# A change to a kernel

A Trainium2 kernel in Tile. Each change is traced through the code before it is run; then its result is given, and at the end why.

## The inputs

From the reference program:

~~~python
D_MODEL = 1024
BATCH = 1
SEQ = 512
DEPTH = 1
PLE_DIM = 256
MLA_HEADS = 8
QK_NOPE_DIM = 64
QK_ROPE_DIM = 32
V_HEAD_DIM = 64
Q_LORA_RANK = 384
KV_LORA_RANK = 256
ROPE_THETA = 10000.0
Q_BLOCK = 128
CONV_CHANNELS = 512
CONV_WIDTH = 31
MLA_WIDTH = MLA_HEADS * V_HEAD_DIM
D_MIX = MLA_WIDTH + CONV_CHANNELS
IN_PROJ_DIM = Q_LORA_RANK + KV_LORA_RANK + QK_ROPE_DIM + 2 * CONV_CHANNELS
D_FF = 2816
FFN_CONV_WIDTH = 3
NORM_EPS = 1e-6
DEPTH_2 = 2
N_A_LAYERS = DEPTH_2 // 2
N_B_LAYERS = DEPTH_2 - N_A_LAYERS
N_HEADS = 16
HEAD_DIM = 64
N_KV_GROUPS = 4
HEADS_PER_GROUP = N_HEADS // N_KV_GROUPS
D_FF_2 = 4 * D_MODEL
CONV_WIDTH_2 = 3
CMP_BLOCK = 32
CMP_STRIDE = 16
SEL_BLOCK = 64
SEL_TOP_N = 16
WINDOW = 512
PHI_HIDDEN = 256
N_BUCKETS = 32
MAX_DISTANCE = 128
EPS = 1e-6
NEG_INF = -1e30
FORCED_SCORE = 1e9
_drawn_inputs = setup_inputs
def setup_inputs(seed=0):
    out = dict(first_inputs(seed))
    for name, value in second_inputs(seed + 1).items():
        if name != "x":
            out[name + "_2"] = value
    return out
def setup_inputs(seed=0):
    import zlib
    import numpy as np
    out = dict(_drawn_inputs(seed))
    spreads = {}
    factors = {'g_q_a': 4.992,
     'g_kv_a': 3.269,
     'conv_b': 8.456,
     'conv_ln_b': 18.153,
     'ffn_dw_b': 8.0,
     'g_ple': 2.901,
     'kv_norm_2': 4.213,
     'cmp_pe_k_2': 8.0,
     'cmp_pe_v_2': 4.277,
     'conv_ln_g': 2.925}
    for name, (base, spread) in spreads.items():
        noise = np.random.default_rng([zlib.crc32(name.encode()), seed]).standard_normal(out[name].shape)
        drawn = base * np.exp(spread * noise) if base else spread * noise
        out[name] = __import__('jax').numpy.asarray(drawn.astype(out[name].dtype))
    for name, factor in factors.items():
        out[name] = (out[name] * factor).astype(out[name].dtype)
    return out
~~~

## The kernel

This version passes the check below. Parts that the changes do not touch are left out, as marked.

~~~python
import math
import numpy as np
import concourse.bass as bass
from concourse import mybir
FT = mybir.dt.float32
FR = mybir.dt.float32r
I32 = mybir.dt.int32
OP = mybir.AluOpType
AF = mybir.ActivationFunctionType
PSUM = bass.MemoryType.PSUM
T = 512
D = 1024
KT = D // 128
MH = 8
NH = 16
DFF1 = 2816
FT1 = DFF1 // 128
DFF2 = 4096
EPS = 1e-6
BIG = 1.0e30
CW = 31
ALL = slice(0, T)
HALVES = (slice(0, T // 2), slice(T // 2, T))
CHUNKS = ((0, 3), (3, 5), (5, 7), (7, 8))
_NEXT = [[("q", 0), ("q", 1)], [("k",)], [("v",)], []]
def _with_out(c):
    return [*_NEXT[:2], _NEXT[2] + [("p", c, 0, 4)], _NEXT[3] + [("p", c, 4, 8)]]
TASKS = [*_NEXT, *_with_out(0), *_with_out(1), [], [], [("p", 2, 0, 2)], [("p", 2, 2, 8)]]
PLACE = (2, 0, 0, 0) * 3 + (0, 0, 0, 0)
SPREAD = (0, 0, 8, 16, 24, 30, 30, 30, 30)
_COLS = [("g_mix_pre", 8), ("g_q_a", 3), ("g_kv_a", 2), ("conv_w", 4 * CW), ("conv_b", 4),
# ... lines 32 to 41 left out
NCOL = _n
def _vec(v):
    return np.asarray(v).reshape(-1, 128).T
def _units(w):
    w = np.asarray(w)
    k, m = w.shape
    return np.ascontiguousarray(
        w.reshape(k // 128, 128, m // 128, 128).transpose(2, 1, 0, 3).reshape(m // 128, 128, k))
def _unit(w):
    w = np.asarray(w)
    k, m = w.shape
    return np.ascontiguousarray(w.reshape(k // 128, 128, m).transpose(1, 0, 2).reshape(128, -1))
def _blocks(w):
    w = np.asarray(w)
    m = w.shape[1]
    a = w.reshape(4, 2, 128, m // 256, 2, 128).transpose(3, 4, 1, 2, 0, 5).reshape(m // 256, 2, 2, 128, 512)
    b = [a[:, i, j] for i, j in ((0, 0), (0, 1), (1, 1), (0, 0), (1, 0), (1, 0), (1, 1))]
    return np.ascontiguousarray(np.concatenate(b, 2))
def _buckets():
    dist = np.arange(T, dtype=np.int32)
    logd = np.log(np.maximum(dist, 1).astype(np.float32) / np.float32(16))
    large = 16 + (logd / np.float32(math.log(128 / 16)) * np.float32(16)).astype(np.int32)
    return np.where(dist < 16, dist, np.minimum(large, 31))
def _rope_consts():
    inv = np.float32(10000.0) ** (-np.arange(0, 32, 2, dtype=np.float32) / np.float32(32))
    r = np.zeros((128, 3), np.float32)
    for d in range(32):
        r[d] = (inv[d % 16], math.pi / 2, 1.0)
        r[32 + d] = (inv[d % 16], 0.0, -1.0 if d < 16 else 1.0)
    return r
def _pack(I):
    f = np.float32
    A = {}
# ... lines 75 to 78 left out
    rep = np.zeros((64, 128), f)
# ... lines 80 to 177 left out
def _body(tc, A, out):
    nc = tc.nc
    V, S, P, G = nc.vector, nc.scalar, nc.tensor, nc.gpsimd
    gp = tc.alloc_tile_pool(name="gp", bufs=1, reuse_waits="tile")
    wp = tc.alloc_tile_pool(name="wp", bufs=2, reuse_waits="tile")
    sp = tc.alloc_tile_pool(name="sp", bufs=2, reuse_waits="tile")
# ... lines 184 to 186 left out
    def psum_phase(name, **n):
        if ps[0] is not None:
            ps[0].release()
        ps[0] = tc.alloc_tile_pool(name=name, bufs=1, space=PSUM, reuse_waits="tile") if n else None
        banks.clear()
        banks.update(n)
    def pool(name, bufs=1, right=False):
        return tc.alloc_tile_pool(name=name, bufs=bufs, reuse_waits="tile",
                                  side="right" if right else "left")
    def temp_phase(name, right=True, at=None, **n):
        tp[:] = [at or pool(name, right=right), n]
    def scratch(tag):
        return tp[0].tile([128, T], FT, name=tag, bufs=tp[1][tag])
    def bank(tag):
        return ps[0].tile([128, T], FT, name=tag, bufs=banks[tag])
    x = [gp.tile([128, T], FT, name=f"x{k}") for k in range(KT)]
    cols = gp.tile([128, NCOL], FT, name="cols")
    nc.sync.dma_start(cols[:, :8], A["cols"][:, :8])
    nc.sync.dma_start(x[0], A["x"][0])
    ones = gp.tile([128, 1], FT, name="ones")
    V.memset(ones, 1.0)
    mhalf = gp.tile([128, 4], FT, name="mhalf")
    V.memset(mhalf, -0.5)
    warm = gp.tile([128, 4], FT, name="warm")
    S.activation(warm, mhalf, AF.Square)
    def col(name, i):
        c = _COL0[name] + i
        return cols[:, c:c + 1]
    def unit(src, gain=None, eng=V, pl=None, size=1024, bufs=(2, 2), dst=None, chunks=1):
        n = src.shape[-1]
        pl = pl or wp
        raw = pl.tile([128, size], FT, name="raw", bufs=bufs[0])[:, :n]
        for i in range(chunks):
            a = slice(i * n // chunks, (i + 1) * n // chunks)
            nc.sync.dma_start(raw[:, a], src[:, a])
        if gain is not None:
            r3 = raw.rearrange("p (k c) -> p k c", k=KT)
            c0 = _COL0[gain]
            G.tensor_tensor(r3, r3, cols[:, c0:c0 + KT, None].to_broadcast([128, KT, n // KT]), op=OP.mult)
        hi, lo = dst or (pl.tile([128, size], FR, name=w, bufs=bufs[1])[:, :n] for w in ("whi", "wlo"))
        for i in range(chunks):
            a = slice(i * n // chunks, (i + 1) * n // chunks)
            S.copy(hi[:, a], raw[:, a])
            eng.tensor_tensor(lo[:, a], raw[:, a], hi[:, a], op=OP.subtract)
        return hi, lo
    def split(src, h, l, scale=None, eng=None):
        if scale is None:
            S.copy(h, src)
            (eng or V).tensor_tensor(l, src, h, op=OP.subtract)
        else:
            S.activation(h, src, AF.Copy, scale=scale)
            V.scalar_tensor_tensor(l, src, scale, h, op0=OP.mult, op1=OP.subtract)
        return h, l
    def split_in(pl, tag, src, scale=None, bufs=None, eng=None):
        h = pl.tile([128, T], FR, name=tag + "h", bufs=bufs)
        l = pl.tile([128, T], FR, name=tag + "l", bufs=bufs)
        return split(src, h, l, scale, eng)
    def mm(acc, u, acts, m=128, c0=0, cols_=128, first=True, last=True, ts=None):
        hi, lo = u
        n = len(acts)
        if ts is not None:
            acc, acts = acc[:, ts], [(h[:, ts], l[:, ts]) for h, l in acts]
        for k, (h, l) in enumerate(acts):
            s = slice(k * cols_ + c0, k * cols_ + c0 + m)
            P.matmul(acc, hi[:, s], h, start=first and k == 0, stop=False)
            P.matmul(acc, hi[:, s], l, start=False, stop=False)
            P.matmul(acc, lo[:, s], h, start=False, stop=last and k == n - 1)
    def gemms(us, acts):
        accs = [bank("mm") for _ in us]
        return accs, [lambda a=a, u=u, ts=ts: mm(a, u, acts, ts=ts) for ts in HALVES for a, u in zip(accs, us)]
    def gemm(src, acts, u=None, tag="mm"):
        acc = bank(tag)
        mm(acc, u or unit(src), acts)
        return acc
    B11, B12, B21, B22, T1, T3, T2, T4 = range(8)
    def pair_sums(k, gain, pl, tpl):
        b, s = [pl.tile([128, 1024], FT, name=f"y{p}").rearrange("p (a t) -> p a t", a=4) for p in "hl"]
        for i in range(2):
            S.activation(b[:, 2 * i:2 * i + 2], x[k + i].rearrange("p (a t) -> p a t", a=2), AF.Copy,
                         scale=col(gain, k + i))
        V.tensor_tensor(s[:, 0], b[:, B11], b[:, B12], op=OP.subtract)
        V.tensor_tensor(s[:, 1], b[:, B22], b[:, B12], op=OP.subtract)
        V.scalar_tensor_tensor(s[:, 2], s[:, 0], -1.0, b[:, B22], op0=OP.mult, op1=OP.subtract)
        V.scalar_tensor_tensor(s[:, 3], s[:, 2], -1.0, b[:, B21], op0=OP.mult, op1=OP.subtract)
        return split(s, *(tpl.tile([128, 4, T // 2], FR, name=f"xt{k}{p}") for p in "hl"))
    def slots(tiles, sums):
        return [[p[:, ts] for p in t] for t in tiles for ts in HALVES] + [[p[:, i] for p in sums] for i in range(4)]
    def pair_units(src, pl):
        a, s = [wp.tile([128, 1024], FT, name="raw", bufs=2) for _ in range(2)]
        z = pl.tile([128, 512], FT, name="zraw")
        nc.sync.dma_start(s, src[:, 1024:2048])
        nc.gpsimd.dma_start(s, src[:, 2048:3072], accum_op=OP.add)
        nc.sync.dma_start(a, src[:, :1024])
        nc.sync.dma_start(z, src[:, 3072:])
        ua, us = [split(r, *(wp.tile([128, 1024], FR, name=w, bufs=2) for w in ("whi", "wlo"))) for r in (a, s)]
        uz = split(z, *(pl.tile([128, 512], FR, name=f"z{p}") for p in "hl"))
        uy = [pl.tile([128, 1024], FR, name=f"y{p}") for p in "hl"]
        a = a[:, 512:]
        V.tensor_tensor(z, s[:, 512:], z, op=OP.add)
        split(z, *(p[:, :512] for p in uy))
        V.tensor_tensor(a, z, a, op=OP.add)
        split(a, *(p[:, 512:] for p in uy))
        return ua, us, uy, uz
    def fast_pair(us, xps, pl, fill):
        ua, us_, uy, uz = us
        H = T // 2
        y1 = bank("y1")[:, :H]
        y4 = bank("mm")[:, :H]
        y2 = bank("mm")[:, :H]
        def prod(acc, u, c0, slot, first):
            hi, lo = u
            for j, xp in enumerate(xps):
                h, l = xp[slot]
                s = slice(c0 + 128 * j, c0 + 128 * j + 128)
                P.matmul(acc, hi[:, s], h, start=first and j == 0, stop=False, skip_group_check=True)
                P.matmul(acc, hi[:, s], l, start=False, stop=False, skip_group_check=True)
                P.matmul(acc, lo[:, s], h, start=False, stop=j == 3, skip_group_check=True)
        def copy(acc):
            t = pl.tile([128, H], FT, name="yc", bufs=4)
            S.copy(t, acc)
            return t
        prod(y1, ua, 0, B11, True)
        p1 = copy(y1)
        prod(y4, us_, 0, T1, True)
        p5 = copy(y4)
        prod(y2, ua, 512, B21, True)
        t1 = tmp()
        V.tensor_tensor(t1[:, :H], y2, p1, op=OP.add)
        prod(y1, uy, 0, T2, False)
        u2 = copy(y1)
        prod(y4, uy, 512, B22, False)
        V.tensor_tensor(t1[:, H:], y4, u2, op=OP.add)
        yield t1
        fill()
        prod(y1, us_, 512, T3, False)
        t2 = tmp()
        V.tensor_tensor(t2[:, H:], y1, p5, op=OP.add)
        fill()
        prod(y1, uz, 0, T4, False)
        S.copy(t2[:, :H], y1)
        yield t2
        fill()
        fill()
    class SumSq:
        def __init__(self, n, fast=False, whole=False):
            self.n, self.k, self.sum, self.last, self.fast = n, [0, 0], None, [None, None], fast
            self.whole = whole
        def add(self, src, ts=ALL):
            hs = [i for i in range(2) if ts in (ALL, HALVES[i])]
            k = self.k[hs[0]]
            if k == 0:
                self.sum = self.sum or scratch("ssq")
                S.activation(self.sum[:, ts], src[:, ts], AF.Square)
            else:
                s = scratch("sq")
                S.activation(s[:, ts], src[:, ts], AF.Square)
                if k < self.n - 1 or self.whole:
                    a = self.sum[:, ts]
                    (V if k >= self.n - 2 or self.fast else G).tensor_tensor(a, a, s[:, ts], op=OP.add)
                else:
                    for i in hs:
                        self.last[i] = s
            for i in hs:
                self.k[i] += 1
        def rstd(self, scale=None, ts=ALL):
            p = bank("t")
            b0, n = ts.start // 128, (ts.stop - ts.start) // 128
            for i in range(n):
                b = b0 + i
                tiles = [self.sum] if self.whole else [self.sum, self.last[b // 2]]
                for j, a in enumerate(tiles):
                    P.matmul(p[:, i:i + 1], a[:, b * 128:(b + 1) * 128], ones, start=j == 0, stop=a is tiles[-1])
            mv = sp.tile([128, 4], FT, name="mv")[:, :n]
            if scale is None:
                V.tensor_scalar(mv, p[:, :n], 1.0 / (128 * self.n), EPS, op0=OP.mult, op1=OP.add)
            else:
                scale = scale[:, b0:b0 + n]
                V.scalar_tensor_tensor(mv, p[:, :n], 1.0 / (128 * self.n), scale, op0=OP.mult, op1=OP.mult)
                V.tensor_tensor(mv, mv, scale, op=OP.mult)
                V.tensor_scalar(mv, mv, EPS, None, op0=OP.add)
            y = sp.tile([128, 4], FT, name="y")[:, :n]
            G.tensor_tensor(y, mv, mhalf[:, :n], op=OP.pow)
            a = sp.tile([128, 4], FT, name="a")[:, :n]
            V.tensor_tensor(a, mv, y, op=OP.mult)
            V.tensor_tensor(a, a, y, op=OP.mult)
            V.tensor_scalar(a, a, -0.5, 1.5, op0=OP.mult, op1=OP.add)
            r = sp.tile([128, 4], FT, name="r", bufs=4)[:, :n]
            V.tensor_tensor(r, y, a, op=OP.mult)
            if scale is not None:
                V.tensor_tensor(r, r, scale, op=OP.mult)
            return r
    def rows(c, p=None, ts=ALL):
        p = p or bank("t")
        for i in range((ts.stop - ts.start) // 128):
            a = ts.start + i * 128
            P.transpose(p[:, a:a + 128], c[:, i:i + 1].to_broadcast([128, 128]), ident)
        return p
    def row_tile(c, square=False):
        r = sp.tile([128, T], FT, name="R", bufs=2)
        S.activation(r, rows(c), AF.Square if square else AF.Copy)
        return r
    def rms(tiles, square=False):
        s = SumSq(len(tiles), whole=True)
        for t in tiles:
            s.add(t)
        c = s.rstd()
        return c, row_tile(c, square)
    def tmp():
        return scratch("tmp")
    def softmax(pl, passes, tab, gate, bufs):
        nm = pl.tile([128, 4], FT, name="nm", bufs=bufs)
        rs = pl.tile([128, 4], FT, name="rs", bufs=bufs)
        c = pl.tile([128, 4], FT, name="cf", bufs=bufs)
        w = [None] * 4
        pw = pl.tile([128, 1280], FT, name="pw", bufs=bufs)
# ... lines 402 to 423 left out
    def weigh(pl, w, vst, o, first, last):
        segs = ((0,), (1,), (2, 3)) if first else ((2, 3), (1,), (0,))
        for js in segs:
# ... lines 427 to 434 left out
            h = pl.tile([128, T], FR, name="pth", bufs=3)
            l = pl.tile([128, T], FR, name="ptl", bufs=3)
# ... lines 437 to 442 left out
    def fold(pl, o, dst, par, ts=ALL, copy=S.copy):
        t = pl.tile([128, T], FT, name="fold", bufs=1)
        a, b = (slice(0, 64), slice(64, 128)) if par == 0 else (slice(64, 128), slice(0, 64))
        copy(t[a, ts], o[b, ts])
        V.tensor_tensor(dst[a, ts], o[a, ts], t[a, ts], op=OP.add)
    def post_norm(src, F, gain, xg, scale=None, ts=ALL):
        for k in range(KT):
            t = tmp()[:, ts]
            V.scalar_tensor_tensor(t, src[k][:, ts], col(gain, k), F[:, ts], op0=OP.mult, op1=OP.mult)
            xk = x[k][:, ts]
            (V if k < 4 else G).tensor_tensor(xk, xk, t, op=OP.add)
            split(xk, xg[k][0][:, ts], xg[k][1][:, ts], scale and col(scale, k))
    def parts(pl, n, bufs=None):
        return [[pl.tile([128, T], FR, name=(f"xg{p}" if bufs else f"xg{k}{p}"), bufs=bufs) for p in "hl"]
                for k in range(n)]
    psum_phase("ps0", mm=6, t=2)
    mx = pool("mx")
    qa = [[mx.tile([128, T], FR, name=f"qa{c}{p}") for p in "hl"] for c in range(3)]
    kva = [[mx.tile([128, T], FR, name=f"kva{c}{p}") for p in "hl"] for c in range(2)]
    temp_phase("tp1", right=False, tmp=3, ssq=2, sq=3)
    cp = [mx.tile([128, CW - 1 + T], FT, name=f"cp{c}") for c in range(4)]
    rope = [mx.tile([128, T], FT, name=f"rope{par}") for par in range(2)]
    G.memset(rope[0][:64], 1.0)
    G.memset(rope[1][64:], 1.0)
    for c in range(4):
        G.memset(cp[c][:, :CW - 1], 0.0)
    xgp = pool("xg1", right=True)
    first = [unit(A["w_in"][0], chunks=2)]
    xg = []
    s1 = SumSq(KT, fast=True)
    for k in range(KT):
        if k > 0:
# ... lines 475 to 477 left out
        if k == 2:
            first.append(unit(A["w_in"][1]))
        h, l = (xgp.tile([128, T], FR, name=f"xg{k}{p}") for p in "hl")
        begin = S.activation(h, x[k], AF.Copy, scale=col("g_mix_pre", k))
        V.scalar_tensor_tensor(l, x[k], col("g_mix_pre", k), h, op0=OP.mult, op1=OP.subtract)
        xg.append((h, l))
    with tc.issue_after(begin.ins):
        for k in range(KT):
            s1.add(x[k])
    ident = gp.tile([128, 128], FT, name="ident")
    nc.sync.dma_start(ident, A["ident"])
    r1 = s1.rstd()
    R1 = row_tile(r1)
    mask = gp.tile([128, T], FT, name="mask")
    nc.sync.dma_start(mask, A["mask"])
    conv_y = [None] * 4
    def conv_taps(c, ks=range(CW - 1)):
        with tc.high_priority(offset=-5000):
            for k in ks:
                w = col("conv_w", c * CW + k)
                if c % 2 == 0:
                    t = mx.tile([128, T], FT, name="tap", bufs=2)
                    S.activation(t, cp[c][:, k:k + T], AF.Copy, scale=w)
                    G.tensor_tensor(conv_y[c], conv_y[c], t, op=OP.add)
                else:
                    V.scalar_tensor_tensor(conv_y[c], cp[c][:, k:k + T], w, conv_y[c], op0=OP.mult, op1=OP.add)
    def conv_in(c):
        pg = gemm(A["w_in"][2 * c], xg, first.pop(0) if first else None)
        pa = gemm(A["w_in"][2 * c + 1], xg, first.pop(0) if first else None)
        gt = tmp()
        V.tensor_tensor(gt, pg, R1, op=OP.mult)
        S.activation(gt, gt, AF.Sigmoid)
        V.tensor_tensor(gt, gt, R1, op=OP.mult)
        V.tensor_tensor(cp[c][:, CW - 1:], pa, gt, op=OP.mult)
        conv_y[c] = mx.tile([128, T], FT, name=f"cy{c}")
        S.activation(conv_y[c], cp[c][:, CW - 1:], AF.Identity, bias=col("conv_b", c),
                     scale=col("conv_w", c * CW + CW - 1))
# ... lines 515 to 518 left out
    posi = xgp.tile([64, T], I32, name="posi")
    nc.sync.dma_start(posi, bass.AP(tensor=A["pos"].tensor, offset=A["pos"].offset, ap=[[0, 64], [1, T]]))
    posf = xgp.tile([64, T], FT, name="posf")
    V.tensor_copy(posf, posi)
    rep = gp.tile([64, 128], FT, name="rep")
    nc.sync.dma_start(rep, A["rep"])
    MAGIC = 12582912.0
    C1 = 6.28125
# ... lines 527 to 529 left out
    n = xgp.tile([64, T], FT, name="rn")
# ... lines 531 to 537 left out
    V.tensor_scalar(tb, tb, ph, None, op0=OP.add)
    V.tensor_scalar(tb, tb, 3.1415925, -3.1415925, op0=OP.min, op1=OP.max)
    S.activation(tb, tb, AF.Sin)
    V.tensor_scalar(tb, tb, sg, None, op0=OP.mult)
    S.copy(rope[0][64:], tb)
    sk = SumSq(2)
    for c in range(2):
        acc = gemm(A["w_in"][8 + c], xg)
        sk.add(acc)
        split(acc, *kva[c], col("g_kv_a", c))
    ukr = unit(A["w_kr"])
    acc = bank("mm")
    mm(acc[:64], ukr, xg, m=64, cols_=64)
    kt_ = xgp.tile([64, T], FT, name="kr")
    V.tensor_tensor(kt_, acc[:64], rope[1][:64], op=OP.mult)
    V.tensor_tensor(kt_, kt_, R1[:64], op=OP.mult)
    prep = bank("mm")
    P.matmul(prep, rep, kt_, start=True, stop=True)
    krr = split_in(mx, "krr", prep)
    sq_ = SumSq(3)
    for c in range(3):
        acc = gemm(A["w_in"][10 + c], xg)
        sq_.add(acc)
        split(acc, *qa[c], col("g_q_a", c))
    ck = sk.rstd(r1)
    Fk = row_tile(ck)
    cq = sq_.rstd(r1)
    Fq = row_tile(cq)
    for par in range(2):
        V.scalar_tensor_tensor(rope[par], rope[par], -rope_sc, Fq, op0=OP.mult, op1=OP.mult)
# ... lines 568 to 570 left out
    psum_phase("ps1", mm=3, s=2, t=2, o=1)
    at = pool("at1", right=True)
    ukb = unit(A["w_kb"], dst=[at.tile([128, 1024], FR, name=f"ukb{p}") for p in "hl"])
    uvb = unit(A["w_vb"])
    vt = at.tile([128, 4, MH // 2, 192], FT, name="vt")
    G.memset(vt[:, :, :, 64:128], 0.0)
    for i in range(4):
        acc = bank("mm")
# ... lines 579 to 587 left out
    def weigh1(w, vst, o, par):
        for js in ((0,), (1,), (2, 3)):
# ... lines 590 to 592 left out
            for j in js:
                seg.append((j, n))
                for i in range(j, 4):
                    P.transpose(t[:, n:n + 128], w[i][:, 128 * j:128 * j + 128], ident)
                    n += 128
            p = at.tile([128, T], FT, name="pt", bufs=3)
            S.copy(p[:, :n], t[:, :n])
            for j, a in seg:
                P.matmul(o[:, 128 * j:], vst(j), p[:, a:a + 128 * (4 - j)], start=par == 0 and j == 0,
                         stop=par == 1 and j == 3)
    cs = []
    def conv_norm(part):
        if part == 0:
# ... lines 606 to 610 left out
            for i in range(4):
                P.matmul(p[:, i:i + 1], s12[:, i * 128:(i + 1) * 128], ones, start=True, stop=True)
            mu = sp.tile([128, 4], FT, name="mu")
            V.tensor_scalar(mu, p[:, :4], 1.0 / 512, None, op0=OP.mult)
            MU = tmp()
# ... lines 616 to 619 left out
        else:
            RL = tmp()
            S.copy(RL, rows(ss.rstd()))
            for c in range(4):
                V.tensor_tensor(conv_y[c], conv_y[c], RL, op=OP.mult)
                S.activation(conv_y[c], conv_y[c], AF.Silu, scale=col("conv_ln_g", c), bias=col("conv_ln_b", c))
                h = mx.tile([128, T], FR, name=f"cs{c}")
                l = mx.tile([128, CW - 1 + T], FR, name=f"cp{c}")
                cs.append(split(conv_y[c], h, l[:, :T]))
    ss = SumSq(4, whole=True)
    o1 = []
    accs = {}
    def start_out(m):
        with tc.high_priority(offset=-300):
            accs[m] = bank("mm")
            mm(accs[m], unit(A["w_o"][m][:, :384]), o1[:3], last=False)
    for hp in range(MH // 2):
        acc = bank("mm")
        mm(acc, ukb, kva, c0=128 * hp, cols_=512)
        ka = {}
        kf = at.tile([128, T], FT, name="kf", bufs=1)
        V.tensor_tensor(kf, acc, Fk, op=OP.mult)
        for par in range(2):
            a = slice(0, 64) if par == 0 else slice(64, 128)
            b = slice(64, 128) if par == 0 else slice(0, 64)
            kh = at.tile([128, T], FR, name="kh", bufs=4)
            kl = at.tile([128, T], FR, name="kl", bufs=4)
            split(kf[a], kh[a], kl[a], eng=G if hp else V)
            nc.sync.dma_start(kh[b].bitcast(FT), krr[0][b].bitcast(FT))
            nc.sync.dma_start(kl[b].bitcast(FT), krr[1][b].bitcast(FT))
            ka[par] = (kh, kl)
        o = bank("o")
        for par in range(2):
# ... lines 653 to 658 left out
            qf = at.tile([128, T], FT, name="qf", bufs=1)
            begin = V.tensor_tensor(qf, acc, tq[par], op=OP.mult)
            qh = at.tile([128, T], FR, name="qh", bufs=2)
            ql = at.tile([128, T], FR, name="ql", bufs=2)
# ... lines 663 to 676 left out
        accs[m] = bank("s")
# ... lines 678 to 680 left out
    e = [ep.tile([128, T], FT, name=f"e{k}") for k in range(KT)]
# ... lines 682 to 684 left out
    mix = [cv.tile([128, T], FT, name=f"mix{m}") for m in range(KT)]
    sm = SumSq(8)
    def mixed(m, acc, ts=ALL):
        S.copy(mix[m][:, ts], acc[:, ts])
        sm.add(mix[m], ts)
# ... lines 690 to 692 left out
    def halves_of(u):
        return [[w[:, 512 * i:512 * i + 512] for w in u] for i in range(2)]
# ... lines 695 to 698 left out
        accs[m] = bank(tag)
    F = []
    for ts, ms in zip(HALVES, ((4, 5, 6, 7), (6, 7, 4, 5))):
# ... lines 702 to 709 left out
    for k in range(2):
        t = cv.tile([128, T], FT, name="pin", bufs=2)
# ... lines 712 to 714 left out
    def embed(ms, pl):
        for m in ms:
            u = [pl.tile([128, 256], FR, name=f"up{p}", bufs=2) for p in "hl"]
            S.copy(e[m], gemm(None, pt, unit(A["w_ple_proj"][m], dst=u)))
    u0 = [unit(A[w][0]) for w in ("w_gate", "w_up")]
# ... lines 720 to 724 left out
    xg = parts(xgp, KT, 9)
# ... lines 726 to 728 left out
    u1 = [unit(A[w][1], dst=[up.tile([128, 1024], FR, name=f"{w}{p}") for p in "hl"], eng=G)
          for w in ("w_gate", "w_up")]
    acc0, steps = gemms(u0 + u1[:1], xg)
    F = rows(r, None, HALVES[1])
# ... lines 733 to 736 left out
    ahead = [acc0[:2], acc0[2:]]
# ... lines 738 to 740 left out
    dn = [ff.tile([128, T], FT, name=f"dn{k}") for k in range(KT)]
    def gate_up(f):
        return [gemm(A[w][f], xg) for w in ("w_gate", "w_up")]
    r2, R2 = rms(x)
    sd = SumSq(8)
    for ch in range(3):
        hid = []
        for f in range(8 * ch, min(8 * ch + 8, FT1)):
            pg, pu = ahead.pop(0) if f < 2 else gate_up(f)
            gpad = ff.tile([128, 2 + T], FT, name="gpad", bufs=2)
# ... lines 751 to 758 left out
            V.tensor_tensor(y, pu, y, op=OP.mult)
            hid.append(split_in(ff, "hid", y, bufs=10))
        for m in range(KT if ch < 2 else 3):
            acc = gemm(A[f"w_down{ch}"][m], hid)
            if ch == 0:
                S.copy(dn[m], acc)
# ... lines 765 to 769 left out
    for m in range(3, 8):
        dst = [ff.tile([128, 768], FR, name=f"ud{m}{p}") for p in "hl"] if m < 6 else None
        ud[m] = unit(A["w_down2"][m], dst=dst)
    acc = {m: bank("mm") for m in ud}
    F = []
    for ts, ms in zip(HALVES, (range(3, 8), (6, 7, *range(3, 6)))):
        for m in ms:
            mm(acc[m], ud[m], hid, ts=ts)
            V.tensor_tensor(dn[m][:, ts], acc[m][:, ts], dn[m][:, ts], op=OP.add)
            sd.add(dn[m], ts)
        r = sd.rstd(r2, ts)
        if ts is HALVES[0]:
            F.append(rows(r, None, ts))
    u0 = [unit(A["w_ple_gate"][m]) for m in range(2)]
    u1 = []
    embed(range(4, 8), ff)
    for m in range(2, 4):
        u1.append([unit(A["w_ple_gate"][m][:, 512 * i:512 * i + 512],
                        dst=[ff.tile([128, T], FR, name="hid" + p, bufs=10) for p in "hl"]) for i in range(2)])
    xg = parts(xgp, KT, 9)
    post_norm(dn, F[0], "g_ffn_post", xg, None, HALVES[0])
    ahead = [bank("mm") for _ in u0 + u1]
    def half(a, u, ts):
        if isinstance(u, list):
            mm(a, u[0], xg[:4], last=False, ts=ts)
            mm(a, u[1], xg[4:], first=False, ts=ts)
        else:
            mm(a, u, xg, ts=ts)
    F = rows(r, None, HALVES[1])
    post_norm(dn, F, "g_ffn_post", xg, None, HALVES[1])
    for ts in HALVES:
        for a, u in zip(ahead, u0 + u1):
            half(a, u, ts)
    for m in range(KT):
        se.add(e[m])
    RE = row_tile(se.rstd())
    ff.release()
    def gated(k, acc, e=e):
        t = tmp()
        S.activation(t, acc, AF.Sigmoid)
        V.scalar_tensor_tensor(e[k], e[k], col("g_ple", k), RE, op0=OP.mult, op1=OP.mult)
        V.tensor_tensor(t, t, e[k], op=OP.mult)
        V.tensor_tensor(x[k], x[k], t, op=OP.add)
    sx = SumSq(8, whole=True)
    for m in range(KT):
        gated(m, ahead.pop(0) if ahead else gemm(A["w_ple_gate"][m], xg))
        sx.add(x[m])
    r4 = sx.rstd()
    tp[0].release()
    ep.release()
    temp_phase("tp4", tmp=4, ssq=2, sq=3)
    md = pool("md", right=True)
    xg = parts(xgp, KT, 9)
    for k in range(KT):
        split(x[k], *xg[k], col("norm_mix0", k))
    R4 = row_tile(r4)
    R4s = row_tile(r4, square=True)
    hid = []
    for c in range(KT):
        pc = gemm(A["a_in"][8 + c], xg)
        pu = gemm(A["a_in"][16 + c], xg)
        pb = gemm(A["a_in"][c], xg)
        t = tmp()
        V.tensor_tensor(t, pc, R4s, op=OP.mult)
        gpad = md.tile([128, 2 + T], FT, name="gpad", bufs=2)
# ... lines 835 to 841 left out
        V.tensor_tensor(y, pb, y, op=OP.mult)
        hid.append(split_in(md, "hid", y, bufs=9))
    sx = SumSq(8, whole=True)
    for m in range(KT):
        acc = gemm(A["a_out"][m], hid)
        t = tmp()
        V.tensor_tensor(t, acc, R4, op=OP.mult)
        V.tensor_tensor(x[m], x[m], t, op=OP.add)
        sx.add(x[m])
    def mlp(l, md, xg, r, full, finished, ready=None, ahead=()):
        R = row_tile(r)
        sx = SumSq(8)
        sw = pool(f"sw{l}")
        tpl = pool(f"xt{l}")
        hids = [[None] * 4 for _ in range(8)]
        def hidden_tile(f, acc, op):
            t = tmp()
            V.scalar_tensor_tensor(t, acc, 0.0, R, op0=op, op1=OP.mult)
            S.activation(t, t, AF.Square)
            hids[f // 4][f % 4] = split_in(md, "hid", t, bufs=9)
        def unit2(c, m):
            return unit(A[f"mlp2_{l}_{c}"][m], pl=sw, size=512, bufs=(2, 3))
        def second(c, m):
            acc = gemm(None, hids[c], unit2(c, m))
            V.tensor_tensor(x[m], acc, x[m], op=OP.add)
        xps = [slots(xg[k:k + 2], pair_sums(k, f"norm_mlp{l}", sw, tpl)) for k in range(0, KT, 2)]
        for f in range(4):
            hidden_tile(f, ahead.pop(0) if ahead else gemm(A[f"mlp1_{l}"][f], xg), OP.max)
        for c in range(1, 8):
            fill = [(c - 1, m) for m in range(KT)]
            for p in range(2):
                us = pair_units(A[f"mlp1f_{l}"][2 * c + p], sw)
                for i, t in enumerate(fast_pair(us, xps, md, lambda: second(*fill.pop(0)))):
                    hidden_tile(4 * c + 2 * p + i, t, OP.min if i else OP.max)
        for m in range(full):
            second(7, m)
            if ready:
                ready(m, ALL)
            sx.add(x[m])
        ms = range(full, KT)
        us = {m: unit2(7, m) if m < KT - 1 else unit(A[f"mlp2_{l}_7"][m]) for m in ms}
        accs = {m: bank("mm") for m in ms}
        for ts, order in zip(HALVES, ([*ms], [*ms[-2:], *ms[:-2]])):
            for m in order:
                mm(accs[m], us[m], hids[7], ts=ts)
                V.tensor_tensor(x[m][:, ts], accs[m][:, ts], x[m][:, ts], op=OP.add)
                if ready:
                    ready(m, ts)
                sx.add(x[m], ts)
            finished(sx.rstd(ts=ts), ts)
        tpl.release()
        sw.release()
    xgp.release()
    xgp = pool("xg5")
    xg = parts(xgp, KT)
# ... lines 897 to 899 left out
    R5 = sp.tile([128, T], FT, name="R", bufs=2)
    def shared(m, ts):
        if m == len(xs):
            xs.append([xgp.tile([128, T], FR, name=f"xg{m}{p}") for p in "hl"])
        split(x[m][:, ts], *(p[:, ts] for p in xs[m]))
    def shared_norm(c, ts):
        S.copy(R5[:, ts], rows(c, None, ts)[:, ts])
    r5 = sx.rstd()
    psum_phase("ps2m", y1=2, mm=4, t=2)
    mlp(0, md, xg, r5, 4, shared_norm, shared)
    md.release()
    tp[0].release()
    b2 = pool("b2")
    at = pool("at2")
    def keys(g):
        acc = bank("mm")
        mm(acc, unit(A["w_k"][g], "kv_norm"), xs)
        f = at.tile([128, T], FT, name="pf", bufs=2)
        V.tensor_tensor(f, acc, R5, op=OP.mult)
        kk = []
        h, l = split_in(at, "st", f, bufs=1, eng=G)
        for b in range(2):
            kh = at.tile([128, T], FR, name="kh", bufs=4)
            kl = at.tile([128, T], FR, name="kl", bufs=4)
            for half in range(2):
                nc.sync.dma_start(kh[64 * half:64 * half + 64].bitcast(FT), h[64 * b:64 * b + 64].bitcast(FT))
                nc.sync.dma_start(kl[64 * half:64 * half + 64].bitcast(FT), l[64 * b:64 * b + 64].bitcast(FT))
            kk.append((kh, kl))
        return kk
    def values(g):
        acc = bank("mm")
        mm(acc, unit(A["w_v"][g], "kv_norm"), xs)
        f = at.tile([128, T], FT, name="pf", bufs=2)
        V.tensor_tensor(f, acc, R5, op=OP.mult)
        t = bank("t")
        for i in range(4):
            P.transpose(t[:, 128 * i:128 * i + 128], f[:, 128 * i:128 * i + 128], ident)
        v = at.tile([128, 4, 2, 128], FR, name="vt", bufs=2)
        split(t.rearrange("p (i b d) -> p i b d", i=4, b=2), v[:, :, :, :64], v[:, :, :, 64:])
        return v
    def queries(g, hp):
        acc = bank("mm")
        mm(acc, unit(A["w_q"][2 * g + hp], "norm_mix1"), xs)
        f = at.tile([128, T], FT, name="pf", bufs=2)
        V.scalar_tensor_tensor(f, acc, -0.125, R5, op0=OP.mult, op1=OP.mult)
        h, l = split_in(at, "st", f, bufs=1, eng=G)
        qs = []
        for par in range(2):
            a = slice(64 * par, 64 * par + 64)
            q = at.tile([128, T], FR, name="q", bufs=6)
            nc.sync.dma_start(q[:64].bitcast(FT), h[a].bitcast(FT))
            nc.sync.dma_start(q[64:].bitcast(FT), l[a].bitcast(FT))
            qs.append(q)
        return qs
    kc = [b2.tile([128, 608], FR, name=f"kc{i}") for i in range(2)]
    for t in kc:
        G.memset(t.bitcast(FT), 0.0)
    vz = b2.tile([128, 4, 4, 128], FR, name="vz")
    G.memset(vz.rearrange("p g a b -> p (g a b)").bitcast(FT), 0.0)
    gcol = b2.tile([128, 4, 48], FT, name="gcol")
    anyc = b2.tile([128, 16], FT, name="anyc")
    nc.scalar.dma_start(anyc, A["anyc"])
    maskc = b2.tile([128, T], FT, name="maskc")
    nc.scalar.dma_start(maskc, A["maskc"])
    cl = pool("cl", right=True)
    cm = pool("cm", right=True)
    def raw(s, accs):
        fh = cm.tile([128, 16, 4, 32], FR, name="fh" + s)
        fl = cm.tile([128, 16, 4, 32], FR, name="fl" + s)
# ... lines 969 to 973 left out
        for gp2 in range(2):
            acc = accs()
            r = cm.tile([128, T], FT, name="kvraw")
            V.tensor_tensor(r, acc, R5, op=OP.mult)
            for gg in range(2):
                g = 2 * gp2 + gg
                src = r[64 * gg:64 * gg + 64]
                for par in range(2):
                    for hf in range(2):
                        v = src[:, 16 * hf:16 * hf + 496].rearrange(
                            "p (n k two) -> p k n two", n=31, k=8)[:, :, :, par]
                        dh = fh[64 * par:64 * par + 64, 8 * hf:8 * hf + 8, g, :31]
# ... lines 986 to 989 left out
    def hidden(s, fh, fl, fill):
        acc = bank("s")
        for c in range(8):
            if fill and c % 2 == 0:
                fill.pop(0)()
            u = unit(A[f"phi_{s}1"][c], pl=cm, size=512, bufs=(4, 3))
            for k in range(2):
                h, l = [f[:, 2 * c + k].rearrange("p a b -> p (a b)") for f in (fh, fl)]
                w = slice(256 * k, 256 * k + 256)
                P.matmul(acc[:, :256], h, u[0][:, w], start=c == 0 and k == 0, stop=False)
                P.matmul(acc[:, :256], h, u[1][:, w], start=False, stop=False)
                P.matmul(acc[:, :256], l, u[0][:, w], start=False, stop=c == 7 and k == 1)
        f = cl.tile([128, 256], FT, name="hf")
        S.copy(f, acc[:, :256])
# ... lines 1004 to 1007 left out
        hh = cl.tile([128, 2, 128 * rep_], FR, name="hh" + s)
        hl = cl.tile([128, 2, 128 * rep_], FR, name="hl" + s)
        for m in range(2):
            b = cl.tile([128, 1], FT, name="peb", bufs=2)
            V.tensor_copy(b, t[:, 128 * m + 31:128 * m + 32])
            y = cl.tile([128, 128], FT, name="hy", bufs=2)
# ... lines 1014 to 1020 left out
    def gates():
        u = unit(A["w_g"], "norm_mix1")
        acc = bank("mm")
        mm(acc[:48], u, xs, m=48, cols_=48)
        f = at.tile([128, T], FT, name="pf", bufs=2)[:48]
        V.tensor_tensor(f, acc[:48], R5[:48], op=OP.mult)
        S.activation(f, f, AF.Sigmoid)
        p = bank("t")
        for i in range(4):
            P.transpose(p[:, 48 * i:48 * i + 48], f[:, 128 * i:128 * i + 128], ident[:48, :48])
        V.tensor_copy(gcol.rearrange("p a b -> p (a b)"), p[:, :192])
    ur = [unit(A["w_raw"][i], "kv_norm") for i in range(2)]
    ahead, steps = gemms(ur, xs)
# ... lines 1034 to 1044 left out
    acc = bank("mm")
# ... lines 1046 to 1050 left out
    acc = bank("mm")
# ... lines 1052 to 1064 left out
    cl.release()
    al = pool("al", right=True)
    aw = pool("aw", right=True)
    temp_phase("", at=al, ssq=1, sq=2)
    def compressed(g):
        tb = aw.tile([128, T], FT, name="tc", bufs=1)
        nc.sync.dma_start(tb, A["biasc"][g])
        V.tensor_tensor(tb, maskc, tb, op=OP.subtract)
        s = bank("s")
        for j in range(4):
            for e_ in range(2):
                a = 128 * g + 96 - 32 * j
                P.matmul(s, kc[e_][:, a:a + 128], qs[g][j], start=j + e_ == 0, stop=j + e_ == 4)
        V.tensor_tensor(tb, s, tb, op=OP.add)
        st = bank("t")
        for i in range(4):
            P.transpose(st[:, 128 * i:128 * i + 128], tb[:, 128 * i:128 * i + 128], ident)
        t3 = tb.rearrange("p (a n) -> p a n", n=32)
        s3 = st.rearrange("p (a n) -> p a n", n=32)
        nm = aw.tile([128, 16], FT, name="nmc", bufs=1)
        V.tensor_reduce(nm, s3, axis=mybir.AxisListType.X, op=OP.min)
        V.tensor_tensor(t3, s3, nm[:, :, None].to_broadcast([128, 16, 32]), op=OP.subtract)
        S.activation(tb, tb, AF.Exp, scale=-1.0)
        rs = nm
        V.tensor_reduce(rs, t3, axis=mybir.AxisListType.X, op=OP.add)
        V.reciprocal(rs, rs)
        V.tensor_tensor(rs, rs, anyc, op=OP.mult)
        gc = gcol[:, :, 12 * g:12 * g + 12].rearrange("p i (j b) -> p i j b", b=3)
        r4 = rs.rearrange("p (i j) -> p i j", i=4)
        V.tensor_tensor(r4, r4, gc[:, :, :, 0], op=OP.mult)
        V.tensor_tensor(t3, t3, rs[:, :, None].to_broadcast([128, 16, 32]), op=OP.mult)
        t = bank("t")
        for i in range(4):
            P.transpose(t[:, 128 * i:128 * i + 128], tb[:, 128 * i:128 * i + 128], ident)
        return split_in(aw, "pc", t, bufs=2)
    sx = SumSq(8)
    obs = []
    def project(c, m):
        acc = bank("mm")
        acts = obs[slice(*CHUNKS[c])]
        mm(acc, unit(A[f"b_o{c}"][m], eng=G), acts)
        V.tensor_tensor(x[m], acc, x[m], op=OP.add)
    def head(g, j, of):
        h = 4 * g + j
        tb = aw.tile([128, T], FT, name="tb", bufs=2)
        nc.sync.dma_start(tb, A["bias"][h])
        G.tensor_tensor(tb, mask, tb, op=OP.subtract)
        o = bank("o")
        place = PLACE[4 * g + j]
        def blocks(n):
            if n == place:
                for e_ in range(2):
                    P.matmul(o, vz[:, g, j, :], pcs[g][e_], start=n == 0 and e_ == 0, stop=n == 2 and e_ == 1)
        for b in range(2):
            blocks(b)
            k = kk[g][b]
            w = softmax(aw, ((qs[g][j], k[0]), (qs[g][j], k[1])), tb,
                        lambda i: gcol[:, i, 3 * h + 1 + b:3 * h + 2 + b], 3)
            weigh(aw, w, lambda jt: vt[g][:, jt, b, :], o, b == 0 and place > 0, b == 1 and place < 2)
        blocks(2)
        if h < NH - 1:
            fold(aw, o, of, j % 2)
        return o
    pcs[0] = compressed(0)
    for g in range(4):
        for j in range(4):
            if j % 2 == 0:
                of = aw.tile([128, T], FT, name="of", bufs=1)
            o = head(g, j, of)
            if j % 2 == 1:
                if g < 3 or j < 3:
                    obs.append(split_in(al, "ob", of, bufs=4, eng=G))
            with tc.high_priority(offset=-100):
                for f, *a in TASKS[4 * g + j]:
# ... lines 1139 to 1143 left out
                    else:
                        (kk if f == "k" else vt)[g + 1] = (keys if f == "k" else values)(g + 1)
            if g < 3 and j == 2:
                pcs[g + 1] = compressed(g + 1)
    psum_phase("ps4", y1=2, mm=4, t=2)
    last = unit(A["b_o_last"], eng=G)
    u0 = [unit(A["mlp1_1"][0], eng=G)]
    xg = parts(xgp, KT)
    obs.append([al.tile([128, T], FR, name=f"ob{p}", bufs=4) for p in "hl"])
    for ts in HALVES:
        fold(aw, o, of, 1, ts, copy=V.tensor_copy)
        h, l = (p[:, ts] for p in obs[-1])
        V.tensor_copy(h, of[:, ts])
        V.tensor_tensor(l, of[:, ts], h, op=OP.subtract)
    ahead = steps = None
    for ts in HALVES:
        for m in range(KT):
            acc = bank("t")
            mm(acc, last, obs[-1:], c0=128 * m, cols_=1024, ts=ts)
            xm = x[m][:, ts]
            V.tensor_tensor(xm, acc[:, ts], xm, op=OP.add)
            split(xm, *(p[:, ts] for p in xg[m]), col("norm_mlp1", m))
            sx.add(x[m], ts)
        if not ahead:
            ahead, steps = gemms(u0, xg)
        steps.pop(0)()
    r6 = sx.rstd()
    aw.release()
    al.release()
    at.release()
    b2.release()
    temp_phase("tp5", tmp=4, ssq=2, sq=3)
    md = pool("md5", right=True)
    def finish(c, ts):
        t = [md.tile([128, 2, T // 2], FT, name="hidh", bufs=9) for _ in range(4)]
        for k in range(KT):
            S.activation(t[k // 2][:, k % 2], x[k][:, ts], AF.Copy, scale=col("final_norm", k))
        RF = rows(c, None, ts)[:, ts]
        for k in range(KT):
            tk = t[k // 2]
            V.tensor_tensor(tk[:, k % 2], tk[:, k % 2], RF, op=OP.mult)
            if k % 2:
                (nc.scalar if k == 5 else nc.sync).dma_start(
                    out.rearrange("k p t -> p k t")[:, k - 1:k + 1, ts], tk)
    mlp(1, md, xg, r6, 4, finish, ahead=ahead)
    md.release()
    psum_phase("")
    tp[0].release()
    for p_ in (xgp, sp, wp, gp):
        p_.release()
def kernel(**inputs):
# ... lines 1195 to 1199 left out
    A = {n: nc.dram_tensor(n, a.shape, mybir.dt.from_np(a.dtype), kind="ExternalInput").ap()
         for n, a in arrays.items()}
    out = nc.dram_tensor("out_0_dram", (KT, 128, T), FT, kind="ExternalOutput").ap()
    with _tile.TileContext(nc, schedule_with_timeline_sim=True) as tc:
        _body(tc, A, out)
    r = _run(nc, [arrays], core_ids=[0])
# ... lines 1206 to 1208 left out
~~~

## The check

Each version is built for the chip and then run in the instruction-level simulator with its race detector on. The run must end, and the outputs must be finite and agree with the reference within bounds. A version can fail by a data race, a semaphore race, a deadlock, NaN or inf, wrong values, a read of memory that it has not written, or a refusal by the build. The simulator fills memory that was never written with NaN and refuses most reads of bytes that still belong to an earlier tile. Tile gives a tile its slot at its first write; tiles of one tag take their slots in the order in which the code first writes them, while other ready work may be reordered; a deadlock over slots is found when the kernel is built. The race detector takes semaphore waits and drains, with what follows from them, as order. Queue order serves between TensorE's matmuls and transposes, except in the row-tile case below; on another engine it does not order a compute instruction's write after an earlier compute instruction's read, whatever the distance. It also counts as data races, when nothing orders them, two engines on one PSUM bank and 32-partition quadrant, reads included; two matmuls from different row tiles of one tiling mode into one bank and quadrant; and two Pool instructions in which different Q7 cores both read or both write the same 16 partitions, the cores being counted from each operand's start partition. A wait on an engine's compute instruction covers its earlier compute instructions. Most reads of SBUF or PSUM bytes last written under another tensor's name are refused, padding included.

## Change 1, to the kernel above

~~~diff
--- before.py
+++ after.py
@@ -551,14 +551,14 @@
     kt_ = xgp.tile([64, T], FT, name="kr")
     V.tensor_tensor(kt_, acc[:64], rope[1][:64], op=OP.mult)
     V.tensor_tensor(kt_, kt_, R1[:64], op=OP.mult)
-    prep = bank("mm")
-    P.matmul(prep, rep, kt_, start=True, stop=True)
-    krr = split_in(mx, "krr", prep)
     sq_ = SumSq(3)
     for c in range(3):
         acc = gemm(A["w_in"][10 + c], xg)
         sq_.add(acc)
         split(acc, *qa[c], col("g_q_a", c))
+    prep = bank("mm")
+    P.matmul(prep, rep, kt_, start=True, stop=True)
+    krr = split_in(mx, "krr", prep)
     ck = sk.rstd(r1)
     Fk = row_tile(ck)
     cq = sq_.rstd(r1)
@@ -848,47 +848,66 @@
         V.tensor_tensor(t, acc, R4, op=OP.mult)
         V.tensor_tensor(x[m], x[m], t, op=OP.add)
         sx.add(x[m])
-    def mlp(l, md, xg, r, full, finished, ready=None, ahead=()):
-        R = row_tile(r)
-        sx = SumSq(8)
+    def mlp(l, md, xg, sx, full, finished, ready=None, ahead=()):
         sw = pool(f"sw{l}")
         tpl = pool(f"xt{l}")
         hids = [[None] * 4 for _ in range(8)]
-        def hidden_tile(f, acc, op):
+        def half_unit(src):
+            return unit(src, pl=sw, size=512, bufs=(2, 3))
+        def first(f):
+            acc = bank("mm")
+            for i in range(2):
+                mm(acc, half_unit(A[f"mlp1_{l}"][f][:, 512 * i:512 * i + 512]), xg[4 * i:4 * i + 4],
+                   first=i == 0, last=i == 1)
+            return acc
+        def pair_weights(c, p):
+            return pair_units(A[f"mlp1f_{l}"][2 * c + p], sw)
+        accs = [ahead.pop(0) if ahead else first(f) for f in range(2)]
+        R = row_tile(sx.rstd())
+        us = pair_weights(1, 0)
+        def finished_tile(f, acc, op):
             t = tmp()
             V.scalar_tensor_tensor(t, acc, 0.0, R, op0=op, op1=OP.mult)
             S.activation(t, t, AF.Square)
             hids[f // 4][f % 4] = split_in(md, "hid", t, bufs=9)
-        def unit2(c, m):
-            return unit(A[f"mlp2_{l}_{c}"][m], pl=sw, size=512, bufs=(2, 3))
         def second(c, m):
-            acc = gemm(None, hids[c], unit2(c, m))
+            acc = bank("mm")
+            mm(acc, half_unit(A[f"mlp2_{l}_{c}"][m]), hids[c])
             V.tensor_tensor(x[m], acc, x[m], op=OP.add)
+        for f in range(2):
+            finished_tile(f, accs[f], OP.max)
         xps = [slots(xg[k:k + 2], pair_sums(k, f"norm_mlp{l}", sw, tpl)) for k in range(0, KT, 2)]
-        for f in range(4):
-            hidden_tile(f, ahead.pop(0) if ahead else gemm(A[f"mlp1_{l}"][f], xg), OP.max)
+        for f in range(2, 4):
+            finished_tile(f, first(f), OP.max)
         for c in range(1, 8):
-            fill = [(c - 1, m) for m in range(KT)]
+            fill = [(c - 1, m) for m in range(KT if c < 7 else full)]
             for p in range(2):
-                us = pair_units(A[f"mlp1f_{l}"][2 * c + p], sw)
-                for i, t in enumerate(fast_pair(us, xps, md, lambda: second(*fill.pop(0)))):
-                    hidden_tile(4 * c + 2 * p + i, t, OP.min if i else OP.max)
+                for i, t in enumerate(fast_pair(us or pair_weights(c, p), xps, md,
+                                                lambda: fill and second(*fill.pop(0)))):
+                    finished_tile(4 * c + 2 * p + i, t, OP.min if i else OP.max)
+                us = None
+        sx = SumSq(8)
         for m in range(full):
             second(7, m)
             if ready:
                 ready(m, ALL)
             sx.add(x[m])
         ms = range(full, KT)
-        us = {m: unit2(7, m) if m < KT - 1 else unit(A[f"mlp2_{l}_7"][m]) for m in ms}
+        us = {m: [half_unit(A[f"mlp2_{l}_{c}"][m]) if m < KT - 1 else
+                  unit(A[f"mlp2_{l}_{c}"][m]) for c in (6, 7)] for m in ms}
         accs = {m: bank("mm") for m in ms}
+        r = []
         for ts, order in zip(HALVES, ([*ms], [*ms[-2:], *ms[:-2]])):
             for m in order:
-                mm(accs[m], us[m], hids[7], ts=ts)
+                for i, u in enumerate(us[m]):
+                    mm(accs[m], u, hids[6 + i], first=i == 0, last=i == 1, ts=ts)
                 V.tensor_tensor(x[m][:, ts], accs[m][:, ts], x[m][:, ts], op=OP.add)
                 if ready:
                     ready(m, ts)
                 sx.add(x[m], ts)
-            finished(sx.rstd(ts=ts), ts)
+            r.append(sx.rstd(ts=ts))
+        for i, ts in enumerate(HALVES):
+            finished(r[i], ts)
         tpl.release()
         sw.release()
     xgp.release()
@@ -904,9 +923,8 @@
         split(x[m][:, ts], *(p[:, ts] for p in xs[m]))
     def shared_norm(c, ts):
         S.copy(R5[:, ts], rows(c, None, ts)[:, ts])
-    r5 = sx.rstd()
     psum_phase("ps2m", y1=2, mm=4, t=2)
-    mlp(0, md, xg, r5, 4, shared_norm, shared)
+    mlp(0, md, xg, sx, 5, shared_norm, shared)
     md.release()
     tp[0].release()
     b2 = pool("b2")
@@ -1146,8 +1164,8 @@
             if g < 3 and j == 2:
                 pcs[g + 1] = compressed(g + 1)
     psum_phase("ps4", y1=2, mm=4, t=2)
-    last = unit(A["b_o_last"], eng=G)
-    u0 = [unit(A["mlp1_1"][0], eng=G)]
+    last = unit(A["b_o_last"], dst=[aw.tile([128, 1280], FR, name="pw", bufs=3)[:, :1024] for _ in range(2)])
+    u0 = [unit(A["mlp1_1"][m]) for m in range(2)]
     xg = parts(xgp, KT)
     obs.append([al.tile([128, T], FR, name=f"ob{p}", bufs=4) for p in "hl"])
     for ts in HALVES:
@@ -1167,7 +1185,7 @@
         if not ahead:
             ahead, steps = gemms(u0, xg)
         steps.pop(0)()
-    r6 = sx.rstd()
+        steps.pop(0)()
     aw.release()
     al.release()
     at.release()
@@ -1185,7 +1203,7 @@
             if k % 2:
                 (nc.scalar if k == 5 else nc.sync).dma_start(
                     out.rearrange("k p t -> p k t")[:, k - 1:k + 1, ts], tk)
-    mlp(1, md, xg, r6, 4, finish, ahead=ahead)
+    mlp(1, md, xg, sx, 5, finish, ahead=ahead)
     md.release()
     psum_phase("")
     tp[0].release()
~~~

### Trace

1. The diff, hunk by hunk.
   - Hunk 1: `prep`, its matmul and `krr` move below the three `w_in[10 + c]` gemms (tag `mm`, 6 banks of `ps0`).
   - Hunk 2a: `mlp` takes `sx` and calls `sx.rstd()` inside. The first hidden tiles use `half_unit` (tags `raw`/`whi`/`wlo` of `sw`, bufs 2/3).
   - Hunk 2b: `us = pair_weights(1, 0)` is issued before `xps = [... pair_sums ...]`. It touches `raw`, `whi`, `wlo` of `wp` and `zraw`, `zh`, `zl`, `yh`, `yl` of `sw`.
   - Hunk 2c: for c=7 the fill has `full` entries, and the tail columns accumulate chunks 6 and 7. `finished` runs after both halves.
   - Hunk 3: `r5` is dropped and `full` becomes 5.
   - Hunk 4: `last` gets `dst` tiles of tag `pw` in `aw`, and `u0` has two units.
   - Hunk 5: a second `steps.pop(0)()` is added and `r6` is dropped.
   - Hunk 6: the second `mlp` call follows suit.

2. Hunk 1. `P.matmul(prep, rep, kt_, ...)` reads `kt_`, written by the two `V.tensor_tensor` lines above it. `rope[1]` is read into `kt_` before `rope[par]` is rescaled, because the rescaling loop still comes later. `krr` is first read at the `kh[b]` DMAs of the attention loop, also later. One more `mm` bank rotation out of 6 is harmless. This closes.

3. Hunk 2a, shapes. `A["mlp1_.."][f][:, 512*i:512*i+512]` is [128, 512]. `half_unit` returns hi/lo with 512 columns, and `mm` with four acts uses columns 0 to 512. The second call has `first=False`, so only i=0, k=0 starts the bank and only i=1, k=3 stops it. Both operands are float32r tiles and the accumulator is one bank. This closes.

4. Hunk 2b, `wp` slots. `pair_units` takes two `raw`, two `whi` and two `wlo` from `wp`, all the slots there. `ua` and `us` stay held until `fast_pair`. Does anything in between need `wp`? `first(2)` and `first(3)` use `half_unit` with `pl=sw`, and `pair_sums` uses `sw` and `tpl`. Nothing else takes `wp`, so this closes.

5. Hunk 2b, `sw` slots. The pool is `sw = pool(f"sw{l}")`, whose default is bufs=1. In `pair_units`: `uy = [pl.tile([128, 1024], FR, name=f"y{p}") for p in "hl"]` with `pl=sw`. That gives tags `yh` and `yl`, one slot each. In `pair_sums`: `b, s = [pl.tile([128, 1024], FT, name=f"y{p}")... for p in "hl"]`, also called with `sw`. These are the same two tags, again with no `bufs` argument. The dtype differs, but the slot goes by tag.

6. Order of first writes for tag `yh`, with l=0.
   - Tile 1 is `uy[0]`, written by `split(z, *(p[:, :512] for p in uy))` inside `pair_weights(1, 0)`.
   - Tile 2 is `b` of `pair_sums(0, ...)`, written by `S.activation(b[:, 2 * i:2 * i + 2], ...)`.
   - Tiles 3 to 5 are the `b` tiles for k=2, 4, 6.

   With one slot, tile 2 waits until every accessor of tile 1 is done. `yl` runs the same way: `uy[1]` first, then `s`.

7. Who reads `uy`? Apart from the splits in `pair_units` that write it, only `fast_pair`: `prod(y1, uy, 0, T2, False)` and `prod(y4, uy, 512, B22, False)`. `prod` reads `h, l = xp[slot]` for all four `xps`. T2 is slot 6, which `slots` takes from `[p[:, i] for p in sums]` with i=2. That is the `split(s, ...)` output of `pair_sums`, tile `xt{k}h`/`xt{k}l`. So `prod(... T2 ...)` needs `s[:, 2]` of k=0, 2, 4, 6.

8. The cycle: `b` and `s` of `pair_sums(0)` wait for `uy` to be released. `uy` is released only after the T2 product. The T2 product waits for `xt0..xt6`, which are computed from `b` and `s`.

9. Could reordering break it? Tiles of one tag are first written in code order, so `pair_sums` cannot take the slot first, and there is no second slot. Before the change all four `pair_sums` preceded every `pair_units`, so each `b`/`s` was released by its own `split` and the share was sound. With the early call the cycle exists on every schedule. It is a deadlock over slots, seen when the kernel is built, already in `mlp(0, ...)`.

10. Hunk 2c. For c=7, `fill` holds (6, 0) to (6, 4), and the lambda tests `fill and` before it pops. Columns 5, 6, 7 then get chunk 6 and chunk 7 in the tail, so no product is lost. The tail holds half units for m=5 and m=6, four `whi` tiles of `sw` against bufs 3. The fourth waits for us[5]'s second-half matmuls. Those need `accs[5]` after its first-half read but not the fourth unit, so reordering might free the slot. This is a possible second stall, not a certain one.

11. Hunk 2c, `hid` slots. `hids[6]` and `hids[7]` hold 8 of 9. `finish` writes its `hidh` tiles after both halves, when those are free. This closes.

12. Hunks 3 to 6. `last` takes two `pw` tiles of `aw`, cut to 1024 columns, under the tag that the printed `softmax` line gives [128, 1280] (bufs comes from `head`'s argument 3). `u0` takes both `wp` slots while `last` no longer needs any. `gemms(u0, xg)` gives 2 x 2 = 4 steps, and two pops for each of the two halves use them all. This closes.

13. Hunk 6, lifetime. The `sx` of the second half of the kernel takes `self.sum` from `scratch("ssq")` while `temp_phase("", at=al, ssq=1, sq=2)` is current, so the tile lies in `al`. `al.release()` now precedes `sx.rstd()`, which moved into `mlp(1, ...)`. That reads a tile whose pool was released. Whether Tile refuses this while tracing, or delays the reuse until that last reader, is not shown. In the first call the `ssq` tile belongs to `tp4`, released only after `mlp(0, ...)`, so that call is sound.

14. Weighing. The certain fault is the `yh`/`yl` cycle in step 8, independent of schedule and found while slots are assigned. The late read out of `al` is a second fault whose form is open: a refusal while tracing would come before the deadlock. The 4-against-3 tail units rank last. The forecast is a deadlock over slots at build.

Verdict before the run: it deadlocks (chance of passing: 3 in 100).

### Result

The version deadlocked.

~~~text
DeadlockException: Deadlock detected!
Tile yh_7251 (needed by I-7253, InstActivation from kernel.py::265) is waiting for a slot of tag 'yh' (without tag= or offset=, a tile's tag is its name) of pool 'sw0' (bufs=1); all of that tag's slots are held by yh_7229.
Tile zraw_7802 (needed by I-7806, InstDMACopy from kernel.py::280) is waiting for a slot of tag 'zraw' (without tag= or offset=, a tile's tag is its name) of pool 'sw0' (bufs=1); all of that tag's slots are held by zraw_7582.
Tile raw_7801 (needed by I-7803, InstDMACopy from kernel.py::277) is waiting for a slot of tag 'raw' (without tag= or offset=, a tile's tag is its name) of pool 'wp' (bufs=2); all of that tag's slots are held by raw_7580, raw_7581.
Tile zh_7595 (needed by I-7597, InstTensorCopy from kernel.py::234) is waiting for a slot of tag 'zh' (without tag= or offset=, a tile's tag is its name) of pool 'sw0' (bufs=1); all of that tag's slots are held by zh_7225.
Tile whi_7587 (needed by I-7589, InstTensorCopy from kernel.py::234) is waiting for a slot of tag 'whi' (without tag= or offset=, a tile's tag is its name) of pool 'wp' (bufs=2); all of that tag's slots are held by whi_7217, whi_7221.
Tile raw_7721 (needed by I-7722, InstDMACopy from kernel.py::221) is waiting for a slot of tag 'raw' (without tag= or offset=, a tile's tag is its name) of pool 'sw0' (bufs=2); all of that tag's slots are held by raw_7561, raw_7687.
Tile whi_7563 (needed by I-7565, InstTensorCopy from kernel.py::229) is waiting for a slot of tag 'whi' (without tag= or offset=, a tile's tag is its name) of pool 'sw0' (bufs=3); all of that tag's slots are held by whi_7469, whi_7503, whi_7543.
If the tiles on a line above must be live at the same time, raise bufs= for their tag or give some of them another tag.
  line 1221, in kernel: with _tile.TileContext(nc, schedule_with_timeline_sim=True) as tc:
~~~

## Trying a fix

Step 8 found it: `yh_7251`, needed by I-7253, is `b` of `pair_sums`; `yh_7229` is `uy[0]`, holding the only `yh` slot of `sw0`. The sums need released `raw` slots instead. Steps 13 and 10 name two further lifetime faults, mended here too.

~~~diff
--- before.py
+++ after.py
@@ -261,5 +261,5 @@
     B11, B12, B21, B22, T1, T3, T2, T4 = range(8)
     def pair_sums(k, gain, pl, tpl):
-        b, s = [pl.tile([128, 1024], FT, name=f"y{p}").rearrange("p (a t) -> p a t", a=4) for p in "hl"]
+        b, s = [pl.tile([128, 1024], FT, name="raw", bufs=2).rearrange("p (a t) -> p a t", a=4) for _ in range(2)]
         for i in range(2):
             S.activation(b[:, 2 * i:2 * i + 2], x[k + i].rearrange("p (a t) -> p a t", a=2), AF.Copy,
@@ -849,10 +849,10 @@
         V.tensor_tensor(x[m], x[m], t, op=OP.add)
         sx.add(x[m])
-    def mlp(l, md, xg, sx, full, finished, ready=None, ahead=()):
+    def mlp(l, md, xg, norm, full, finished, ready=None, ahead=()):
         sw = pool(f"sw{l}")
         tpl = pool(f"xt{l}")
         hids = [[None] * 4 for _ in range(8)]
-        def half_unit(src):
-            return unit(src, pl=sw, size=512, bufs=(2, 3))
+        def half_unit(src, dst=None):
+            return unit(src, pl=sw, size=512, bufs=(2, 3), dst=dst)
         def first(f):
             acc = bank("mm")
@@ -864,5 +864,5 @@
             return pair_units(A[f"mlp1f_{l}"][2 * c + p], sw)
         accs = [ahead.pop(0) if ahead else first(f) for f in range(2)]
-        R = row_tile(sx.rstd())
+        R = row_tile(norm())
         us = pair_weights(1, 0)
         def finished_tile(f, acc, op):
@@ -877,5 +877,5 @@
         for f in range(2):
             finished_tile(f, accs[f], OP.max)
-        xps = [slots(xg[k:k + 2], pair_sums(k, f"norm_mlp{l}", sw, tpl)) for k in range(0, KT, 2)]
+        xps = [slots(xg[k:k + 2], pair_sums(k, f"norm_mlp{l}", wp, tpl)) for k in range(0, KT, 2)]
         for f in range(2, 4):
             finished_tile(f, first(f), OP.max)
@@ -894,5 +894,6 @@
             sx.add(x[m])
         ms = range(full, KT)
-        us = {m: [half_unit(A[f"mlp2_{l}_{c}"][m]) if m < KT - 1 else
+        zs = [sw.tile([128, 512], FR, name=f"z{p}") for p in "hl"]
+        us = {m: [half_unit(A[f"mlp2_{l}_{c}"][m], zs if (m, c) == (full, 6) else None) if m < KT - 1 else
                   unit(A[f"mlp2_{l}_{c}"][m]) for c in (6, 7)] for m in ms}
         accs = {m: bank("mm") for m in ms}
@@ -925,5 +926,5 @@
         S.copy(R5[:, ts], rows(c, None, ts)[:, ts])
     psum_phase("ps2m", y1=2, mm=4, t=2)
-    mlp(0, md, xg, sx, 5, shared_norm, shared)
+    mlp(0, md, xg, sx.rstd, 5, shared_norm, shared)
     md.release()
     tp[0].release()
@@ -1187,4 +1188,5 @@
         steps.pop(0)()
         steps.pop(0)()
+    r6 = sx.rstd()
     aw.release()
     al.release()
@@ -1204,5 +1206,5 @@
                 (nc.scalar if k == 5 else nc.sync).dma_start(
                     out.rearrange("k p t -> p k t")[:, k - 1:k + 1, ts], tk)
-    mlp(1, md, xg, sx, 5, finish, ahead=ahead)
+    mlp(1, md, xg, lambda: r6, 5, finish, ahead=ahead)
     md.release()
     psum_phase("")
~~~

The raw tiles of `pair_weights(1, 0)` have their last readers inside `pair_units`, before any product, so the sums can take both slots while `uy` stays live. `r6` is computed while `al` lives, and the `zh`/`zl` slots, free after the last T4 product, leave three half units for three `whi` slots. No pool grows. What remains is a fault in left-out lines or an order that the deadlock hid. Chance of passing: 86 in 100.

The patched version passed the check.

The run confirms that the slot cycle is gone; the patched version was not run on a chip. The patch cures the fault for the check and keeps the early `pair_weights(1, 0)`. The sums now wait for that call's `raw` tiles, and the second `mlp` takes `r6` computed before it. Issuing `pair_weights` below `xps` would also remove this cycle, but it would give up the early call. "two further lifetime faults": steps 13 and 10 leave both open, and no run tested either hunk alone.

## Why change 1 failed

The deciding rule comes from the check's own text and the message: tiles of one tag take slots in code order, and a slot is freed only when its users are done. Before the change every `pair_sums` preceded every `pair_units`. Each `b` was released after the `s[:, 3]` line that last reads it, and each `s` after its `split`, before `uy` needed the slot.

On a chip. The build stops while the instructions are being ordered, so no program exists and nothing reaches a chip.

The trace in hindsight. The forecast was right. Steps 5 to 9 decided it.

Step 2, "One more `mm` bank rotation out of 6": `prep` only moved, so the count is unchanged.

Step 9, "each `b`/`s` was released by its own `split`": that holds for `s` alone. `split(s, ...)` does not read `b`, whose last reader is the `V.scalar_tensor_tensor(s[:, 3], ...)` line; the conclusion stands.

Step 12, "`last` no longer needs any": its hi/lo go to `pw`, but `unit` still takes `raw` from `wp`.

Step 14, "a second fault" for the late read out of `al`: no run bears that out. The deadlock was raised at the `with _tile.TileContext(...)` line, where the scheduling is done after the whole body has been traced, so Tile did not refuse the read while tracing. The patched version computes `r6` before `aw.release()`, so whether the late read would have been sound stays open.

Step 10's four `whi` against three slots stays open: the patched version gives one of those half units the `zh`/`zl` tiles, and the four-tile form was not run past this deadlock. Step 12 drew on a printed line of the partly omitted `softmax`.

To carry over. When a prefetch is hoisted above other code, list the tags that both use, with the number of slots of each. The build deadlocks if every slot of a tag is held by tiles that cannot be released until a later tile of the same tag has been written, as with the one slot each of `yh` and `yl` here.
